# A change to a kernel

A Trainium2 kernel in raw Bass. Each change is traced through the code before it is run; then its result is given, and at the end why.

## The inputs

From the reference program:

~~~python
D_MODEL = 1024
BATCH = 1
SEQ = 1024
DEPTH = 2
GRID_W = 64
CTX_LEN = 256
EPS = 1e-6
NEG_INF = -1e30
HEAD_DIM = 64
N_Q_HEADS = (D_MODEL // 2) // HEAD_DIM
N_KV_HEADS = N_Q_HEADS // 4
Q_GROUP = N_Q_HEADS // N_KV_HEADS
WINDOW = 128
BLOCK = 128
ROPE_BASE = 10000.0
ATT_WIDTH = N_Q_HEADS * HEAD_DIM
KV_WIDTH = N_KV_HEADS * HEAD_DIM
GM_WIDTH = D_MODEL // 2
GM_GROUPS = 8
GM_GROUP_DIM = GM_WIDTH // GM_GROUPS
CHUNK = 128
Q_END = ATT_WIDTH
KV_END = Q_END + 2 * KV_WIDTH
IN_WIDTH = KV_END + 2 * GM_WIDTH
MIX_WIDTH = ATT_WIDTH + GM_WIDTH
POOL_SIZES = (2, 4, 8, 16)
POOL_GROUPS = len(POOL_SIZES)
POOL_GROUP_DIM = D_MODEL // POOL_GROUPS
D_FF_DENSE = 256 * ((8 * D_MODEL // 3 + 255) // 256)
N_EXPERTS = 8
TOP_K = 2
D_FF_EXPERT = 7 * D_MODEL // 2
N_EVEN = (DEPTH + 1) // 2
N_ODD = DEPTH // 2
kernel_name = "hybrid_window_gmlp_pool_moe_dit"
_drawn_inputs = setup_inputs
def setup_inputs(seed: int = 0) -> dict:
    key = jax.random.key(seed)
    ks = jax.random.split(key, 24)
    D = D_MODEL
    f32 = jnp.float32
    nrm = lambda k, shp, s: jax.random.normal(k, shp, f32) * s
    return {
        "x": nrm(ks[0], (BATCH, SEQ, D), 1.0),
        "c": nrm(ks[1], (BATCH, D), 1.0),
        "ctx": nrm(ks[2], (BATCH, CTX_LEN, D), 1.0),
        "c_ctx": nrm(ks[3], (D,), 1.0),
        "w_ada": nrm(ks[4], (DEPTH, D, 6 * D), D ** -0.5),
        "b_ada": nrm(ks[5], (DEPTH, 6 * D), 0.02),
        "w_in": nrm(ks[6], (N_EVEN, D, IN_WIDTH), D ** -0.5),
        "attn_sink": nrm(ks[7], (N_EVEN, N_Q_HEADS), 1.0),
        "gm_gain": 1.0 + nrm(ks[8], (N_EVEN, GM_WIDTH), 0.1),
        "gm_w_s": nrm(ks[9], (N_EVEN, GM_GROUPS, CHUNK, CHUNK), CHUNK ** -0.5),
        "gm_b_s": 1.0 + nrm(ks[10], (N_EVEN, GM_GROUPS, CHUNK), 0.1),
        "w_out": nrm(ks[11], (N_EVEN, MIX_WIDTH, D), MIX_WIDTH ** -0.5),
        "ffn_w_gate": nrm(ks[12], (N_EVEN, D, D_FF_DENSE), D ** -0.5),
        "ffn_w_up": nrm(ks[13], (N_EVEN, D, D_FF_DENSE), D ** -0.5),
        "ffn_w_down": nrm(ks[14], (N_EVEN, D_FF_DENSE, D), D_FF_DENSE ** -0.5),
        "pool_w": nrm(ks[15], (N_ODD, POOL_GROUPS, POOL_GROUP_DIM, POOL_GROUP_DIM), POOL_GROUP_DIM ** -0.5),
        "pool_scale": 1.0 + nrm(ks[16], (N_ODD, D), 0.1),
        "router_w": nrm(ks[17], (N_ODD, D, N_EXPERTS), D ** -0.5),
        "moe_w_gate": nrm(ks[18], (N_ODD, N_EXPERTS, D, D_FF_EXPERT), D ** -0.5),
        "moe_w_up": nrm(ks[19], (N_ODD, N_EXPERTS, D, D_FF_EXPERT), D ** -0.5),
        "moe_w_down": nrm(ks[20], (N_ODD, N_EXPERTS, D_FF_EXPERT, D), D_FF_EXPERT ** -0.5),
        "final_gain": 1.0 + nrm(ks[21], (D,), 0.1),
    }
def setup_inputs(seed=0):
    import zlib
    import numpy as np
    out = dict(_drawn_inputs(seed))
    spreads = {}
    factors = {'attn_sink': 31.127}
    for name, (base, spread) in spreads.items():
        noise = np.random.default_rng([zlib.crc32(name.encode()), seed]).standard_normal(out[name].shape)
        drawn = base * np.exp(spread * noise) if base else spread * noise
        out[name] = __import__('jax').numpy.asarray(drawn.astype(out[name].dtype))
    for name, factor in factors.items():
        out[name] = (out[name] * factor).astype(out[name].dtype)
    return out
~~~

## The kernel

This version passes the check below. Parts that the changes do not touch are left out, as marked.

~~~python
import itertools
from contextlib import ExitStack
import numpy as np
import concourse.bass as bass
from concourse import mybir
P = 128
D = 1024
SEQ = 1024
CTX_LEN = 256
DEPTH = 2
GRID_W = 64
EPS = 1e-6
NEG_INF = -1e30
HEAD = 64
Q_HEADS = D // 2 // HEAD
KV_WIDTH = Q_HEADS // 4 * HEAD
Q_END = Q_HEADS * HEAD
KV_END = Q_END + 2 * KV_WIDTH
GM_GROUPS = 8
WINDOW = 128
POOL_SIZES = (2, 4, 8, 16)
ROPE_BASE = 10000.0
FF_DENSE = 2816
FF_EXPERT = 3584
# ... lines 25 to 31 stand in the diff
TX = SEQ // P
TC = CTX_LEN // P
CHUNK_FF = 256
FB = CHUNK_FF // P
TOKENS = 512
TILES_PASS = TOKENS // P
EARLY_TILES = 3
ROUND = 16
W_OUT_ROWS = 2
W_OUT_BLOCKS = KD // W_OUT_ROWS
WIDTHS = tuple(range(P, TOKENS + 1, ROUND))
MAX_PASSES = N_EXPERTS + (TOP_K * SEQ - N_EXPERTS) // TOKENS
MAX_PASSES_PAD = 16
SLOT_TILES = MAX_PASSES * TILES_PASS
LISTED_TILES = SLOT_TILES + TILES_PASS
def constants():
    f = np.float32
    out = {"ident": np.eye(P, dtype=f), "ones": np.ones((P, P), f)}
    axis = HEAD // 2
    inv = (f(ROPE_BASE) ** (-np.arange(0, axis, 2, dtype=f) / f(axis))).astype(f)
    t = np.arange(SEQ)
    angle = np.stack([(t // GRID_W).astype(f)[:, None] * inv, (t % GRID_W).astype(f)[:, None] * inv], 1)
    cos, sin = np.cos(angle).astype(f), np.sin(angle).astype(f)
    out["cos"] = np.stack([cos, cos], 2).reshape(SEQ, HEAD)
    out["sin"] = np.stack([-sin, sin], 2).reshape(SEQ, HEAD)
    q, k = np.arange(P)[:, None], np.arange(-P, 2 * P)[None, :]
    out["mask"] = np.where(abs(k - q) <= WINDOW, 0.0, NEG_INF).astype(f)
    full = np.zeros((len(POOL_SIZES), SEQ, SEQ), f)
    for g, w in enumerate(POOL_SIZES):
        for i in range(SEQ):
            lo, hi = max(i - w // 2, 0), min(i + (w - 1 - w // 2), SEQ - 1) + 1
            full[g, lo:hi, i] = f(1.0) / f(hi - lo)
            full[g, i, i] -= f(1.0)
    tile = [slice(i * P, (i + 1) * P) for i in range(TX)]
    out["band"] = np.stack([full[:, tile[i], tile[i]] for i in (0, 1, TX - 1)], 1)
    out["edge"] = np.stack([full[:, tile[0], tile[1]], full[:, tile[1], tile[0]]], 1)
    out["before"] = np.triu(np.ones((P, P), f), 1)
    out["count_up"] = np.arange(MAX_PASSES_PAD, dtype=f)
    out["lanes"] = np.arange(P, dtype=f)
    out["tile_starts"] = np.arange(LISTED_TILES + 1, dtype=f) * f(P)
    out["width_starts"] = np.array((0,) + WIDTHS[:-1], f)
    out["half_starts"] = (np.arange(TOKENS // ROUND) * 2 * ROUND).astype(f)
    out["spare_starts"] = (SEQ + np.arange(LISTED_TILES) % TILES_PASS * P).astype(f)
    out["tokens"] = (np.arange(TX)[None, :] * P + np.arange(P)[:, None]).astype(np.int32)
    return {name: np.ascontiguousarray(a) for name, a in out.items()}
def phase_semaphores(nc, ctx, phase):
    used = []
    def clear():
        nc.clear_and_free_semaphores(used)
        nc.all_engine_barrier(sem_only=True)
    def sem(name):
        used.append(nc.alloc_semaphore(f"{phase}_{name}"))
        return used[-1]
    ctx.callback(clear)
    return sem
def modulation_phase(nc, mod, dram, keep, first_load):
    F, R = mybir.dt.float32, mybir.dt.float32r
    ACT, ALU = mybir.ActivationFunctionType, mybir.AluOpType
    ctx = ExitStack()
    with ctx:
        def sb(n, s, d=F):
            return ctx.enter_context(nc.sbuf_tensor(f"mod_{n}", s, d))
        def ps(n, s):
            bank = ctx.enter_context(nc.psum_tensor(f"mod_{n}_ps", [P, 512], F))
            if len(s) == 3:
                return bank[:, 0:s[1] * s[2]].rearrange("p (a b) -> p a b", a=s[1])
            return bank[:, 0:s[1]]
        sem = phase_semaphores(nc, ctx, "mod")
        WBUF = 3
        w_sb = [sb(f"w{i}", [P, KD, 512]) for i in range(WBUF)]
        b_sb = [sb(f"b{i}", [P, 512]) for i in range(WBUF)]
        x_sb = sb("x", [P, TX + TC, D])
        c_col = sb("c", [P, 2, KD])
        c_silu = keep["c_silu"]
        lhs_mixed = sb("lhs_mixed", [P, KD, P])
        wide = [sb(f"wide{i}", [P, 512]) for i in range(2)]
        square = sb("square", [P, D])
        sums = sb("sums", [P, TX + TC])
        eps = sb("eps", [P, 1])
        root = sb("root", [P, TX + TC])
# ... lines 112 to 220 left out
                dve.wait_ge(wide_mm, n + 1)
                if n >= 2:
                    dve.wait_ge(col_mm, n - 1)
                dve.tensor_tensor(wide[n % 2][:, :], wide_ps[n % 2][:, :], b_sb[n % WBUF][:, :], ALU.add).then_inc(wide_out, 1)
            def columns_of(n):
                dve.wait_ge(col_mm, n + 1)
                vec, half = n // 2, (n % 2) * 4
                dve.tensor_scalar(keep["attn_cols"][:, 1 - vec, half:half + 4], col_ps[n % 2][:, :, 0], float(vec), None, ALU.add)
                dve.tensor_scalar(keep["attn_cols"][:, 3 - vec, half:half + 4], col_ps[n % 2][:, :, 1], float(vec), None, ALU.add)\
                   .then_inc(col_out, 1)
            def chunk(n):
                sums_of(n)
                if n >= 1:
                    columns_of(n - 1)
            def normalize(g):
                first, tiles, _ = GROUPS[g]
                dve.wait_ge(rooted, g + 1)
                dve.reciprocal(rstd[:, first:first + tiles], root[:, first:first + tiles]).then_inc(inverted, 1)
                dve.wait_ge(inverted, g + 1)
                for t in range(first, first + tiles):
                    dve.tensor_scalar(x_sb[:, t, :], x_sb[:, t, :], rstd[:, t:t + 1], None, ALU.mult).then_inc(normed, 1)
            chunk(0)
            chunk(1)
            normalize(0)
            for n in range(2, CHUNKS):
                chunk(n)
            normalize(1)
            columns_of(CHUNKS - 1)
            normalize(2)
            i = 0
            for first, tiles, _ in GROUPS:
                for k in range(KD):
                    dve.wait_ge(rounded, i + 1)
                    here = slice(first * P, (first + tiles) * P)
                    dve.tensor_tensor(keep["x_lo"][:, k, here], x_full[:, i % 2, 0:tiles * P],
                                      keep["x_hi"][:, k, here].bitcast(F), ALU.subtract).then_inc(split, 1)
                    i += 1
def projection_phase(nc, w_in, w_ada, dram, keep):
    F, R = mybir.dt.float32, mybir.dt.float32r
    ACT, ALU = mybir.ActivationFunctionType, mybir.AluOpType
    ctx = ExitStack()
    with ctx:
        def sb(n, s, d=F):
            return ctx.enter_context(nc.sbuf_tensor(f"proj_{n}", s, d))
        def ps(n, s):
            bank = ctx.enter_context(nc.psum_tensor(f"proj_{n}_ps", [P, 512], F))
            if len(s) == 3:
                return bank[:, 0:s[1] * s[2]].rearrange("p (a b) -> p a b", a=s[1])
            return bank[:, 0:s[1]]
        sem = phase_semaphores(nc, ctx, "proj")
        W = 256
        w_hi = [sb(f"w_hi{i}", [P, KD, W], R) for i in range(2)]
        def in_place(n, s):
            raw = nc.alloc_sbuf_tensor_at(f"proj_raw_{n}", s, F, offset=nc.sbuf_base)
            return sb(n, s, R), raw
        w_lo, raw = zip((keep["w_first_lo"], keep["w_first_raw"]), in_place("w_lo1", [P, KD, W]))
        cos = sb("cos", [P, TX, HEAD])
        sin = sb("sin", [P, TX, HEAD])
        with_cos = sb("with_cos", [P, W])
        with_sin = sb("with_sin", [P, W])
        roped = [sb(f"roped{i}", [P, 2 * W], R) for i in range(2)]
        square = sb("square", [P, W])
        out_ps = [ps(f"out{i}", [P, W]) for i in range(4)]
        turn_ps = [ps(f"turn{i}", [P, 4, P]) for i in range(2)]
        vec_ps = ps("vec", [P, 512])
        w_mod = [nc.alloc_sbuf_tensor_at(f"proj_w_mod{i}", [P, KD // 2, D], F, offset=keep["q_parts_at"] + i * (KD // 2) * D * 4)
                 for i in range(2)]
        mod_acc = [nc.alloc_sbuf_tensor_at(f"proj_mod_acc{i}", [P, D], F, offset=keep["k_parts_at"] + i * D * 4) for i in range(2)]
        w_mod_ld = [sem(f"w_mod_ld{i}") for i in range(2)]
        summed, pick_ok, vec_mm, vec_out = (sem(n) for n in ("summed", "pick_ok", "vec_mm", "vec_out"))
        tab_ld, raw_ld = sem("tab_ld"), [sem(f"raw_ld{i}") for i in range(2)]
        rounded, split, mm, turned, turned_out, ready, chain, squared = (
            sem(n) for n in ("rounded", "split", "mm", "turned", "turned_out", "ready", "chain", "squared"))
        left = {"dve": sem("left_dve"), "act": sem("left_act")}
        PIECES = ["u0", "u1", "v0", "v1", "q0", "q1", "kv"]
        UNITS = [(i, t) for i, piece in enumerate(PIECES) for t in range(TX + TC if piece == "kv" else TX)]
        who = ["act" if PIECES[i][0] in "uv" else "dve" for i, _ in UNITS]
        nth = [who[:u + 1].count(who[u]) for u in range(len(UNITS))]
        turns = [u for u, w in enumerate(who) if w == "dve"]
        last_unit = [max(u for u, (j, _) in enumerate(UNITS) if j == i) for i in range(len(PIECES))]
# ... lines 301 to 307 stand in the diff
        def _(sp):
            rows = w_in.rearrange("a (k p) f -> p (a k) f", p=P)
            for i, piece in enumerate(PIECES):
                if i >= 2:
                    sp.wait_ge(mm, last_unit[i - 2] + 1)
                to, done = raw[i % 2], raw_ld[i % 2]
                at = {"q0": 0, "q1": W, "kv": Q_END, "u0": KV_END, "u1": KV_END + W, "v0": KV_END + 2 * W,
                      "v1": KV_END + 3 * W}[piece]
                if i > 0:
                    sp.dma_start(to[:, :, :], rows[:, :, at:at + W]).then_inc(done, 16)
                if i == 0:
                    sp.dma_start(cos[:, :, :], dram["cos"].rearrange("(t p) f -> p t f", p=P)).then_inc(tab_ld, 16)
                    sp.dma_start(sin[:, :, :], dram["sin"].rearrange("(t p) f -> p t f", p=P)).then_inc(tab_ld, 16)
        def loads(i):
            return 16 * (i // 2 + i % 2)
        @block.tensor
        def _(pe):
            def turn(u):
                if who[u] == "act":
                    return
                i = turns.index(u)
                pe.wait_ge(ready, i + 1)
                if i >= 2:
                    pe.wait_ge(turned_out, i - 1)
                for j in range(4):
                    last = pe.transpose(turn_ps[i % 2][:, j, :], roped[i % 2][:, j * P:(j + 1) * P].bitcast(F),
                                        keep["ident"][:, :])
                last.then_inc(turned, 1)
            def reduce(v):
                if v == 0:
                    pe.wait_ge(pick_ok, 2)
                pe.wait_ge(summed, (v + 1) * KD)
                for half in range(2):
                    row = 2 * v + half
                    last = pe.matmul(vec_ps[0:VEC_ROWS, :], keep["pick"][:, VEC_ROWS - 1 - row:2 * VEC_ROWS - 1 - row],
                                     mod_acc[v % 2][:, half * 512:(half + 1) * 512], start=(row == 0),
                                     stop=(row == 2 * PROJ_VECTORS - 1))
                last.then_inc(vec_mm, 1)
            for u, (i, t) in enumerate(UNITS):
                pe.wait_ge(split, i + 1)
                if u >= 4:
                    pe.wait_ge(left[who[u - 4]], nth[u - 4])
                bank = out_ps[u % 4]
                here = slice(t * P, (t + 1) * P)
                for k in range(KD):
                    wh, wl = w_hi[i % 2][:, k, :], w_lo[i % 2][:, k, :]
                    pe.matmul(bank[:, :], keep["x_hi"][:, k, here], wh, start=(k == 0), stop=False)
                    pe.matmul(bank[:, :], keep["x_hi"][:, k, here], wl, start=False, stop=False)
                    last = pe.matmul(bank[:, :], keep["x_lo"][:, k, here], wh, start=False, stop=(k == KD - 1))
                last.then_inc(mm, 1)
                if u >= 1:
                    turn(u - 1)
                if u in reduced_at:
                    reduce(reduced_at.index(u))
            turn(len(UNITS) - 1)
        @block.scalar
        def _(act):
            def round_piece(i):
                if i == 0:
                    act.wait_ge(keep["first_ld"], 16)
                else:
                    act.wait_ge(raw_ld[i % 2], loads(i))
                if i >= 2:
                    act.wait_ge(mm, last_unit[i - 2] + 1)
                act.activation(w_hi[i % 2][:, :, :], raw[i % 2][:, :, :], ACT.Copy).then_inc(rounded, 1)
            def copy_turned(u):
                i = turns.index(u)
                piece, t = PIECES[UNITS[u][0]], UNITS[u][1]
                act.wait_ge(turned, i + 1)
                if i == 0:
                    act.wait_ge(summed, SUMS)
                if piece == "kv" and t == 0:
                    act.wait_ge(vec_mm, PROJ_VECTORS)
                    act.activation(keep["vec_part"][:, :], vec_ps[0:VEC_ROWS, :], ACT.Copy).then_inc(vec_out, 1)
                if piece[0] == "q":
                    to = keep["q_parts"][:, 4 * int(piece[1]):4 * int(piece[1]) + 4, t * P:(t + 1) * P]
                    act.activation(to, turn_ps[i % 2][:, :, :], ACT.Copy, scale=float(HEAD) ** -0.5).then_inc(turned_out, 1)
                else:
                    act.activation(keep["k_parts"][:, :, t * P:(t + 1) * P], turn_ps[i % 2][:, :, :], ACT.Copy)\
                       .then_inc(turned_out, 1)
# ... lines 388 to 487 left out
        def _(pool):
# ... lines 489 to 491 left out
            for j in range(MOD_LOADS):
                layer, vec = REST_VECTORS[j // 2]
# ... lines 494 to 500 left out
def attention_phase(nc, sink, w_ada, b_ada, gm, dram, keep):
    F, R = mybir.dt.float32, mybir.dt.float32r
    ACT, ALU, AX = mybir.ActivationFunctionType, mybir.AluOpType, mybir.AxisListType
    ctx = ExitStack()
    with ctx:
        def sb(n, s, d=F):
            return ctx.enter_context(nc.sbuf_tensor(f"att_{n}", s, d))
# ... lines 508 to 514 left out
        def top_sb(n, s, d=F):
            return ctx.enter_context(nc.sbuf_tensor(f"att_{n}", s, d, side="right"))
# ... lines 517 to 541 left out
        VECTORS = REST_VECTORS[PROJ_VECTORS:]
# ... lines 543 to 578 left out
        def _(pe):
# ... lines 580 to 625 left out
            def add_vector(i):
# ... lines 627 to 629 left out
                for half in range(2):
                    row = 2 * (PROJ_VECTORS + i) + half
                    pe.matmul(vec_ps, keep["pick"][:, VEC_ROWS - 1 - row:2 * VEC_ROWS - 1 - row],
                              keep["mod_sum"][:, i, half * 512:(half + 1) * 512], start=(i == 0 and half == 0), stop=False)
# ... lines 634 to 656 left out
        def _(dve):
# ... lines 658 to 681 left out
            def add_modulation(m):
                i, k = divmod(m, KD)
                to, c = keep["mod_sum"][:, i, :], keep["c_silu"][:, 0, k:k + 1]
# ... lines 685 to 765 left out
def mixer_output_phase(nc, gm, ffn_w, dram, keep):
    F, R = mybir.dt.float32, mybir.dt.float32r
    ACT, ALU = mybir.ActivationFunctionType, mybir.AluOpType
    ctx = ExitStack()
    with ctx:
        def sb(n, s, d=F):
            return ctx.enter_context(nc.sbuf_tensor(f"mix_{n}", s, d))
# ... lines 773 to 783 left out
        first = ctx.enter_context(nc.sbuf_tensor("mix_first", [VEC_ROWS, 2, P], F, side="right"))
# ... lines 785 to 788 left out
        eps, ssum, sroot, srstd = (
            ctx.enter_context(nc.sbuf_tensor(f"mix_{n}", [P, w], F, side="right"))
# ... lines 791 to 992 left out
        def _(dve):
# ... lines 994 to 1010 left out
            def columns():
                dve.wait_ge(col_mm, 1)
                for i, (layer, vector) in enumerate(REST_VECTORS):
# ... lines 1014 to 1069 left out
def pool_phase(nc, pool_scale, router_w, ident, dram, keep):
    F, R = mybir.dt.float32, mybir.dt.float32r
    ACT, ALU = mybir.ActivationFunctionType, mybir.AluOpType
    ctx = ExitStack()
    with ctx:
        def sb(n, s, d=F):
            return ctx.enter_context(nc.sbuf_tensor(f"pool_{n}", s, d))
# ... lines 1077 to 1386 left out
def routing_phase(nc, dram, keep):
    F, I = mybir.dt.float32, mybir.dt.int32
    ACT, ALU, AX = mybir.ActivationFunctionType, mybir.AluOpType, mybir.AxisListType
    ctx = ExitStack()
    with ctx:
        def sb(n, s, d=F):
            return ctx.enter_context(nc.sbuf_tensor(f"route_{n}", s, d))
# ... lines 1394 to 1400 left out
        before = sb("before", [P, P])
# ... lines 1402 to 1581 left out
def output_phase(nc, keep, out):
    F, I = mybir.dt.float32, mybir.dt.int32
    ACT, ALU = mybir.ActivationFunctionType, mybir.AluOpType
    ctx = ExitStack()
    with ctx:
        def sb(n, s, d=F):
            return ctx.enter_context(nc.sbuf_tensor(f"out_{n}", s, d))
# ... lines 1589 to 1634 left out
def expert_mlp_phase(nc, name, shape, weights, columns, ident, rows_of, y_rows, table, aside=None, gate_row=None, results=None, y_out=None, x_rows=None, early=None, pooled=None, x2=None, pool_mod=None):
    F, R = mybir.dt.float32, mybir.dt.float32r
# ... lines 1637 to 1640 left out
    with ctx:
        def sb(n, s, d=F):
            return ctx.enter_context(nc.sbuf_tensor(f"{name}_{n}", s, d))
# ... lines 1644 to 2426 left out
                        dve.wait_ge(weighed, p + 1)
                    dve.tensor_scalar(y_out[:, t, D // 2:D], result_ps(t, 1)[:, :], weight_at(t), None, ALU.mult)\
                       .then_inc(y_right, TILES_PASS - tiles + 1 if t == tiles - 1 else 1)
                return leaving
            if table is not None:
                rest_g(0, 0, 0)
                rest_u(0, 0, 0)
            if table is not None:
                for k in range(KD):
                    split_tokens(0, k)
            else:
                dve.sem_inc(x_split, KD)
            each_width(dve, "dve", one_pass)
def backbone(nc, a, tables, out):
    F, R, I = mybir.dt.float32, mybir.dt.float32r, mybir.dt.int32
    dram = dict(tables)
    for name, shape, dtype in (("pool_mod", [4, D], F), ("x2", [SEQ, D], F), ("x3", [SEQ + TOKENS, D], F),
                               ("xn", [SEQ + TOKENS, D], F)):
        dram[name] = nc.dram_tensor(f"scratch_{name}", shape, dtype).ap()
    outer = ExitStack()
    with outer:
        outer.enter_context(nc.allow_non_contiguous_dma(reason="small vectors and tables, one number to a partition"))
        def sb(stack, n, s, d=F):
            return stack.enter_context(nc.sbuf_tensor(n, s, d))
        keep = {
            "ident": sb(outer, "ident", [P, P]),
            "ffn_cols": sb(outer, "ffn_cols", [P, 3, KD]),
            "moe_cols": sb(outer, "moe_cols", [P, 3, KD]),
            "weight": sb(outer, "weight", [P, TOP_K, TX]),
            "token_of": sb(outer, "token_of", [P, LISTED_TILES], I),
            "weight_of": sb(outer, "weight_of", [P, LISTED_TILES]),
            "row_now": sb(outer, "row_now", [P, TILES_PASS], I),
            "weight_now": sb(outer, "weight_now", [P, TILES_PASS]),
            "token_now": sb(outer, "token_now", [P, TILES_PASS], I),
            "tokens": sb(outer, "tokens", [P, TX], I),
            "table": sb(outer, "table", [1, 2, MAX_PASSES_PAD], I),
        }
        picked = outer.enter_context(nc.semaphore("picked"))
        gathered = outer.enter_context(nc.semaphore("gathered"))
        named = outer.enter_context(nc.semaphore("named"))
        keep["x_st"] = [outer.enter_context(nc.semaphore(f"x_st{i}")) for i in range(2)]
        keep["ffn_first_ld"] = outer.enter_context(nc.semaphore("ffn_first_ld"))
        right, right_short, left, tokens_side, tokens_ps = (ExitStack() for _ in range(5))
        with left:
            keep["attn_cols"] = left.enter_context(nc.sbuf_tensor("attn_cols", [P, 4, KD], F))
            keep["c_silu"] = left.enter_context(nc.sbuf_tensor("c_silu", [P, 2, KD], F))
            with right:
                with tokens_side:
                    for name in ("x_hi", "x_lo"):
                        keep[name] = tokens_side.enter_context(nc.sbuf_tensor(name, [P, KD, SEQ + CTX_LEN], R))
                    keep["w_first_raw"] = nc.alloc_sbuf_tensor_at("w_first_raw", [P, KD, CHUNK_FF], F, offset=nc.sbuf_base)
                    keep["w_first_lo"] = tokens_side.enter_context(nc.sbuf_tensor("w_first_lo", [P, KD, CHUNK_FF], R))
                    keep["first_ld"] = outer.enter_context(nc.semaphore("first_ld"))
                    def first_load(sp):
                        piece = a["w_in"].rearrange("a (k p) f -> p (a k) f", p=P)[:, :, KV_END:KV_END + CHUNK_FF]
                        sp.dma_start(keep["w_first_raw"][:, :, :], piece).then_inc(keep["first_ld"], 16)
                    modulation_phase(nc, a, dram, keep, first_load)
                    for name, shape in (("v_gm", [P, TX, D // 2]), ("u", [P, TX, D // 2]), ("v_sums", [P, TX, 2]),
                                        ("pick", [P, 2 * VEC_ROWS - 1]), ("vec_part", [VEC_ROWS, 512])):
                        keep[name] = right.enter_context(nc.sbuf_tensor(name, shape, F, side="right"))
                        keep[f"{name}_at"] = nc.sbuf_top
                    for name, shape, dtype in (("q_parts", [P, Q_HEADS, SEQ], R), ("k_parts", [P, 4, SEQ + CTX_LEN], R),
                                               ("v", [P, TX + TC, KV_WIDTH], F)):
                        keep[name] = right_short.enter_context(nc.sbuf_tensor(name, shape, dtype, side="right"))
                        keep[f"{name}_at"] = nc.sbuf_top
                    projection_phase(nc, a["w_in"], a["w_ada"], dram, keep)
                keep["gate0"] = left.enter_context(nc.sbuf_tensor("gate0", [P, D], F))
                keep["att"] = left.enter_context(nc.sbuf_tensor("att", [P, Q_HEADS // 2, SEQ], F))
                x_first_at = nc.sbuf_base
                keep["x_first_at"] = x_first_at
                keep["x_first"] = nc.alloc_sbuf_tensor_at("x_first", [P, TILES_PASS, D], F, offset=x_first_at)
                pool_tables = len(POOL_SIZES) * (3 * P + D // len(POOL_SIZES) // P * (D // len(POOL_SIZES))) * 4
                keep["ffn_x_at"] = x_first_at + TILES_PASS * D * 4 + pool_tables + FFN_X_FROM
                keep["ffn_x"] = nc.alloc_sbuf_tensor_at("ffn_x_early", [P, KD, 2, TOKENS], R, offset=keep["ffn_x_at"])
                keep["ffn_x_raw"] = nc.alloc_sbuf_tensor_at("ffn_x_raw", [P, KD, 2, TOKENS], F, offset=keep["ffn_x_at"])
                keep["ffn_first_raw"] = nc.alloc_sbuf_tensor_at("ffn_first_raw", [P, KD, 2, CHUNK_FF], F,
                                                                offset=keep["ffn_x_at"] + KD * 2 * TOKENS * 4)
                keep["ffn_first_lo"] = nc.alloc_sbuf_tensor_at("ffn_first_lo", [P, KD, 2, CHUNK_FF], R,
                                                               offset=keep["ffn_x_at"] + KD * 2 * TOKENS * 4)
                keep["ffn_first_hi"] = nc.alloc_sbuf_tensor_at("ffn_first_hi", [P, KD, 2, CHUNK_FF], R, offset=keep["u_at"])
                keep["w_out_ld"] = [left.enter_context(nc.semaphore(f"w_out_ld{b}")) for b in range(W_OUT_BLOCKS)]
                keep["gm_bias_ld"] = left.enter_context(nc.semaphore("gm_bias_ld"))
                gm = {"x": a["x"], "w_s": a["gm_w_s"], "b_s": a["gm_b_s"], "gain": a["gm_gain"], "w_out": a["w_out"]}
                with nc.sbuf_tensor("mod_sum", [P, len(REST_VECTORS) - PROJ_VECTORS, D], F) as keep["mod_sum"]:
                    keep["w_out_raw_at"] = nc.sbuf_base
                    keep["w_out_raw"] = nc.alloc_sbuf_tensor_at("w_out_raw", [P, KD, D], F, offset=nc.sbuf_base)
                    at = keep["gm_bias_at"] = nc.sbuf_base + 2 * KD * D * 4
                    for name, shape in (("gm_bias", [P, GM_GROUPS]), ("vec", [VEC_ROWS, 512]), ("w_s_t", [P, GM_GROUPS, P])):
                        keep[name], keep[f"{name}_at"] = nc.alloc_sbuf_tensor_at(name, shape, F, offset=at), at
                        at += int(np.prod(shape[1:])) * 4
                    keep["gm_small_end"] = at
                    with right_short:
                        attention_phase(nc, a["attn_sink"], a["w_ada"], a["b_ada"], gm, dram, keep)
                    keep["ffn_first_ps"] = [tokens_ps.enter_context(nc.psum_tensor(f"ffn_first_{n}", [P, 512], F)) for n in "gu"]
                    mixer_output_phase(nc, gm, (a["ffn_w_gate"], a["ffn_w_up"]), dram, keep)
        def tile_rows(y):
            return lambda p, t: y[bass.ds((p * TILES_PASS + t) * P, P), :]
        def token_tile(pool, p, t, to):
            return pool.dma_start(to, dram["xn"][(p * TILES_PASS + t) * P:(p * TILES_PASS + t + 1) * P, :])
        groups = len(POOL_SIZES)
        pooling, wide = ExitStack(), D // groups
        with pooling:
            keep["moe_rows_at"] = nc.sbuf_base
            keep["moe_rows"] = nc.alloc_sbuf_tensor_at("moe_rows", [P, TILES_PASS, D], F, offset=nc.sbuf_base)
            keep["dense_rows"] = sb(pooling, "dense_rows", [P, TILES_PASS, D])
            keep["pool_stored"] = pooling.enter_context(nc.semaphore("pool_stored"))
            keep["early_eps"] = sb(pooling, "early_eps", [P, 1])
            for name in ("early_sums", "early_root", "early_rstd"):
                keep[name] = sb(pooling, name, [P, TILES_PASS])
            keep["pool_edge"] = sb(pooling, "pool_edge", [P, groups, 2, P])
            sb(pooling, "to_x_first", [P, (x_first_at - nc.sbuf_base) // 4])
            sb(pooling, "x_first_place", [P, TILES_PASS, D])
            for name, shape in (("pool_band", [P, groups, 3, P]),
                                ("pool_weights", [P, groups, wide // P, wide])):
                keep[name] = sb(pooling, name, shape)
            tables_aside = (
                (keep["pool_band"][:, :, :, :], dram["band"].rearrange("g e s t -> s g e t")),
                (keep["pool_edge"][:, :, :, :], dram["edge"].rearrange("g e s t -> s g e t")),
                (keep["pool_weights"][:, :, :, :], a["pool_w"].rearrange("a g (c p) d -> p (a g) c d", p=P)),
                *((dram["xn"][SEQ + i * P:SEQ + (i + 1) * P, :].rearrange("p (k q) -> p k q", q=P),
                   keep["ident"][:, :].unsqueeze(1).to_broadcast([P, KD, P])) for i in range(TILES_PASS)))
            expert_mlp_phase(nc, "ffn", (SEQ // TOKENS, FF_DENSE // CHUNK_FF), (a["ffn_w_gate"], a["ffn_w_up"], a["ffn_w_down"]),
                             keep["ffn_cols"], keep["ident"], token_tile, tile_rows(dram["x2"]), None, tables_aside,
                             y_out=keep["dense_rows"], x_rows=keep["x_first"], early=keep, pooled=keep, x2=dram["x2"], pool_mod=dram["pool_mod"])
            tokens_ps.close()
            keep["logits"] = sb(pooling, "logits", [P, TX, N_EXPERTS])
            keep["pool_h_hi"] = nc.alloc_sbuf_tensor_at("pool_h_hi", [P, TX, D], R, offset=nc.sbuf_base)
            keep["xn_rows"] = sb(pooling, "xn_rows", [P, TX, D])
            keep["pool_x"] = sb(pooling, "pool_x", [P, TX, D])
            pool_phase(nc, a["pool_scale"], a["router_w"], keep["ident"], dram, keep)
            routing_phase(nc, dram, keep)
        def slot_tile(pool, p, t, to):
            if t == 0:
                pool.tensor_copy(keep["token_now"][:, :], keep["token_of"][:, bass.ds(p * TILES_PASS, TILES_PASS)]).then_inc(picked, 1)
                pool.wait_ge(picked, p + 1)
            pool.sem_inc(gathered, 1)
            rows = bass.IndirectOffsetOnAxis(ap=keep["token_now"][:, t:t + 1], axis=0)
            return pool.indirect_dma_start(to, None, dram["xn"][0:SEQ, :], rows, bounds_check=SEQ - 1, oob_is_err=False)
        class results:
            weight_now = keep["weight_now"]
            spare_rows = [dram["x3"][SEQ + t:SEQ + t + 1, :] for t in range(TILES_PASS)]
            @staticmethod
            def name_rows(pool, p):
                here = bass.ds(p * TILES_PASS, TILES_PASS)
                pool.tensor_copy(keep["row_now"][:, :], keep["token_of"][:, here]).then_inc(named, 1)
                pool.wait_ge(named, p + 1)
                return pool.tensor_copy(keep["weight_now"][:, :], keep["weight_of"][:, here])
            @staticmethod
            def take(pool, t, to):
                pool.sem_inc(gathered, 1)
                return pool.indirect_dma_start(to, None, dram["x3"][0:SEQ, :], bass.IndirectOffsetOnAxis(ap=keep["row_now"][:, t:t + 1], axis=0),
                                               bounds_check=SEQ - 1, oob_is_err=False)
            @staticmethod
            def finish_rows(pool):
                ALU = mybir.AluOpType
                tiles, square, gain = keep["out_early"][:, 0:2, :], keep["out_early"][:, 2, :], keep["out_gain"]
                mean, guess, part = (keep["out_norm"][:, i * TX:(i + 1) * TX] for i in range(3))
                whole = out.rearrange("a (t p) d -> (a t) p d", p=P)
                chain_n = [0]
                def link(ins):
                    chain_n[0] += 1
                    ins.then_inc(keep["out_chain"], 1)
                    pool.wait_ge(keep["out_chain"], chain_n[0])
                def load(n):
                    if n >= TX + 2:
                        pool.wait_ge(keep["out_st"][n % 2], 16 * ((n - TX - 2) // 2 + 1))
                    t = n % TX
# ... lines 2594 to 2661 left out
~~~

## The check

Each version is built for the chip and then run in the instruction-level simulator with its race detector on. The run must end, and the outputs must be finite and agree with the reference within bounds. A version can fail by a data race, a semaphore race, a deadlock, NaN or inf, wrong values, a read of memory that it has not written, or a refusal by the build. The simulator fills memory that was never written with NaN and refuses most reads of bytes that still belong to an earlier tile. The race detector takes semaphore waits and drains, with what follows from them, as order. Queue order serves between TensorE's matmuls and transposes, except in the row-tile case below; on another engine it does not order a compute instruction's write after an earlier compute instruction's read, whatever the distance. It also counts as data races, when nothing orders them, two engines on one PSUM bank and 32-partition quadrant, reads included; two matmuls from different row tiles of one tiling mode into one bank and quadrant; and two Pool instructions in which different Q7 cores both read or both write the same 16 partitions, the cores being counted from each operand's start partition. A wait on an engine's compute instruction covers its earlier compute instructions. Most reads of SBUF or PSUM bytes last written under another tensor's name are refused, padding included.

## Change 1, to the kernel above

~~~diff
--- before.py
+++ after.py
@@ -25,7 +25,7 @@
 N_EXPERTS = 8
 TOP_K = 2
 REST_VECTORS = [(0, v) for v in range(2, 6)] + [(1, v) for v in range(6)]
-PROJ_VECTORS = 5
+PROJ_VECTORS = 7
 VEC_ROWS = 2 * len(REST_VECTORS)
 FFN_X_FROM = 80 * 1024
 KD = D // P
@@ -301,7 +301,7 @@
         MOD_PIECES = 4
         SUMS = PROJ_VECTORS * KD
         MOD_LOADS = 2 * PROJ_VECTORS
-        reduced_at = [10 + 7 * i for i in range(PROJ_VECTORS)]
+        reduced_at = [7 + 5 * i for i in range(PROJ_VECTORS)]
         ROUND_AT, REST_AT = 3, 4
         block = ctx.enter_context(nc.Block())
         @block.sync
~~~

### Trace

1. Hunk 1: `PROJ_VECTORS` goes 5 to 7. Touched: `SUMS` (40 to 56), `MOD_LOADS` (10 to 14), `vec_mm` counts, the rows of `vec_ps`, `VECTORS` in attention (5 to 3), and `mod_sum`, whose shape is `[P, len(REST_VECTORS) - PROJ_VECTORS, D]`. Every address taken from `nc.sbuf_base` inside the `mod_sum` context moves too. Hunk 2: `reduced_at` becomes 7, 12, 17, 22, 27, 32, 37 (it was 10, 17, 24, 31, 38).

2. Indices. `REST_VECTORS` has 4+6 = 10 entries, so `REST_VECTORS[j // 2]` with j to 13 reaches entry 6. `VEC_ROWS` is 20 and `pick` has 39 columns. Row 0 takes 19:39, row 13 takes 6:26. In attention, rows 2*(7+i)+half for i = 0..2 are 14..19, the last taking columns 0:20. All are in bounds. `start=(row == 0)` and `stop` at row 13 agree with seven vectors.

3. Does PE hang in `reduce`? UNITS number 6*8+10 = 58, with u/v pieces 0..31, q 32..47 and kv 48..57. The last reduce is at 37, before kv. `reduce(v)` waits `summed >= 8(v+1)`: 8 at u=7, 32 at u=22, 56 at u=37. `copy_turned` for the first turn, u=32, waits `summed >= 56`. `turn(35)` has i=3 and needs `turned_out >= 2`, so all sums must finish while PE is near unit 36. With two `mod_acc` slots, sums of v=6 need only vector 4 reduced, at u=27. That is earlier than 32, so no cycle appears in the printed waits.

4. The summing loop is left out. If the 56 sums divide over `MOD_PIECES = 4`, each piece holds 14. Sum 24 (v=3) falls in piece 1 and needs the reduce at 12, below 16. Sum 32 falls in piece 2 and needs 17, below 24. Sum 40 falls in piece 2 and needs 22, below 24. Sum 48 falls in piece 3 and needs 27, below 32. No cycle follows under that reading, which stays unconfirmed.

5. Overlays in projection. `w_mod` takes 2*16 KiB over `q_parts` (32 KiB), guarded by `act.wait_ge(summed, SUMS)`. `mod_acc` takes 8 KiB over `k_parts`, whose writes start with kv, after `act.wait_ge(vec_mm, PROJ_VECTORS)`, now 7. Both guards scale with the constant.

6. The moved addresses. `x_first_at = nc.sbuf_base` is taken after `att` and before `mod_sum`, so `mod_sum` starts there. `x_first` is `[P, TILES_PASS, D]` = 4*4096 = 16384 bytes per partition. Before the change `mod_sum` held 5*4096 = 20480 bytes, so `x_first` lay wholly inside it. After it, `mod_sum` holds 3*4096 = 12288 bytes.

7. Then `keep["w_out_raw_at"] = nc.sbuf_base` is x_first_at+12288, and `w_out_raw`, `[P, KD, D]`, takes 32768 bytes from there. `x_first` tile 3 covers x_first_at+12288 to +16384. That is exactly row k=0 of `w_out_raw`. Both are placed by address with `alloc_sbuf_tensor_at`, so no allocator check separates them.

8. Do the lifetimes separate them? The `w_out_ld` semaphores belong to the weight's early loads, and `gm_bias_at` starts 2*KD*D*4 = 64 KiB further on, which suggests both w_out halves sit in this span. `mixer_output_phase` runs inside the `mod_sum` context, so its left tensors also begin at +12288. `x_first` goes to the dense MLP as `x_rows=keep["x_first"]`, hence it is filled by then, most naturally in the mixer tile by tile. Tiles 4..7 of the mixer still multiply by w_out row k=0 after tile 3 is produced. The mixer's writes are left out, so the exact instruction is not visible.

9. Would a wait order these? With 20 KiB of `mod_sum`, the `x_first` writes needed order only against `mod_sum` readers. No printed line orders a tile 3 write after the last w_out read. PE would be in tile 4's matmuls reading k=0 while another engine or a DMA writes tile 3. Later tiles would read bytes last written under `x_first`, a refusal met after the race.

10. Other moved places: `ffn_x_at` is counted from `x_first_at` and stays. `gm_bias`, `vec` and `w_s_t` move down 8 KiB together with their recorded addresses, and move away from the ffn regions. Space shrinks, so the build has no new shortage.

11. Weighing: the projection counts close. The 4 KiB overlap of `x_first` tile 3 with w_out row 0 is certain in address and very likely in time. Forecast: an unordered write and read in the mixer phase, a data race, ahead of the foreign-tile read or wrong values.

Verdict before the run: it fails with a data race (chance of passing: 12 in 100).

### Result

The version failed with a data race.

~~~text
RaceCondition: Single-core race (core 0)
WRITE(x_first_2992) without proper synchronization with prior op READ(mix_w_lo) which is PE instruction #2661, but this WRITE is only synchronized with PE instructions through #2655.
Prior Instruction I-5666 :  PE Matmult out=[dt.float32@mix_y0_ps_set:[[512, 128], [1, 512]]] in=[dt.float32r@mix_w_lo_set:[[8192, 128], [1, 512]], dt.float32r@mix_cat_hi0_set:[[1024, 128], [1, 128]]] start_tensor_calc=False stop_tensor_calc=False tile_size=(128, 128) tile_position=(0, 0) 
Current Instruction I-6015 : ACT Activation wait:S[mix_x_ok]>=4 out=[dt.float32@x_first_2992_set+3072:[[4096, 128], [1, 1024]], dt.float32@mix_ssum_set+3:[[8, 128], [1, 1]]] in=[dt.float32@mix_x_new1_5350_set:[[1024, 128], [1, 1024]], 0, 1, 0] func=ActivationFunctionType.Square  update:S[mix_squared]++1
~~~

## Why change 1 failed

Another version passed the same check. Against the failing version:

~~~diff
--- before.py
+++ after.py
@@ -26,6 +26,7 @@
 TOP_K = 2
 REST_VECTORS = [(0, v) for v in range(2, 6)] + [(1, v) for v in range(6)]
 PROJ_VECTORS = 7
+MOD_SUM_PLACES = 5
 VEC_ROWS = 2 * len(REST_VECTORS)
 FFN_X_FROM = 80 * 1024
 KD = D // P
@@ -2507,7 +2508,7 @@
                 keep["w_out_ld"] = [left.enter_context(nc.semaphore(f"w_out_ld{b}")) for b in range(W_OUT_BLOCKS)]
                 keep["gm_bias_ld"] = left.enter_context(nc.semaphore("gm_bias_ld"))
                 gm = {"x": a["x"], "w_s": a["gm_w_s"], "b_s": a["gm_b_s"], "gain": a["gm_gain"], "w_out": a["w_out"]}
-                with nc.sbuf_tensor("mod_sum", [P, len(REST_VECTORS) - PROJ_VECTORS, D], F) as keep["mod_sum"]:
+                with nc.sbuf_tensor("mod_sum", [P, MOD_SUM_PLACES, D], F) as keep["mod_sum"]:
                     keep["w_out_raw_at"] = nc.sbuf_base
                     keep["w_out_raw"] = nc.alloc_sbuf_tensor_at("w_out_raw", [P, KD, D], F, offset=nc.sbuf_base)
                     at = keep["gm_bias_at"] = nc.sbuf_base + 2 * KD * D * 4
~~~

`x_first` is placed by address at `x_first_at = nc.sbuf_base`, where `mod_sum` starts next. It takes 4*4096 = 16384 bytes. `mod_sum` is sized `len(REST_VECTORS) - PROJ_VECTORS`, so raising `PROJ_VECTORS` from 5 to 7 shrinks it from 20480 to 12288 bytes. What follows `mod_sum` then starts 12288 bytes in, under tile 3 of `x_first`.

The message shows that pair. The ACT Square writes `x_first_2992_set+3072`, element 3072 being byte 12288. PE Matmult I-5666 reads `mix_w_lo` there, as instruction #2661, while the write is ordered with PE only through #2655. Likely `mix_w_lo` stands where `w_out_raw` was placed; its declaration is left out. The deciding rule comes from the message: the write must be ordered after the earlier read, and its waits do not reach that far.

`MOD_SUM_PLACES = 5` restores 20480 bytes, so `x_first` again ends 4096 bytes before its neighbour. That cures the overlap. Only three places hold sums. `x_first` reaches into the fourth, and the fifth is the 4096 bytes left clear.

On a chip the engines run independently, and the overview page of the Trainium skill calls unsynced access to one memory a real hazard. A later tile's matmul could also read weights already overwritten, which gives wrong values (not run).

The trace in hindsight. Steps 6 and 7 decided it: 16384 bytes of `x_first` against 12288 of `mod_sum`, leaving tile 3 on the neighbour's first 4096 bytes. The message's offset 3072 confirms that. Step 8 rested on left-out mixer lines and guessed the writer and the reader; the result settles them as an ACT Square output and a PE read of `mix_w_lo`, not of `w_out_raw` by name. Step 4 rested on an unseen summing loop; the repaired version keeps seven vectors and the new `reduced_at` and passes, which settles in the simulator that no deadlock lies there. Step 9's second fault, a read of bytes last written under `x_first`, goes with the overlap in the passing version.

To carry over. When a constant sizes a tensor, check what is placed by address over its start and what is placed after its end: a smaller tensor can uncover an overlay that only its old size kept clear.
